# A change to a kernel

A Trainium2 kernel in Tile for eight cores. Each change is traced through the code before it is run; then its result is given, and at the end why.

## The inputs

From the reference program:

~~~python
D_MODEL = 1024
BATCH = 1
SEQ = 1024
DEPTH = 1
CHUNK = 64
Q_BLOCK = 128
SB_HEAD_DIM = 64
SB_HEADS = D_MODEL // 128
SB_WIDTH = SB_HEADS * SB_HEAD_DIM
SSM_WIDTH = D_MODEL // 2
SSM_GROUP = 16
SSM_GROUPS = SSM_WIDTH // SSM_GROUP
SSM_STATE = 64
N_MEM = 256
XA_HEADS = 4
XA_HEAD_DIM = D_MODEL // XA_HEADS
D_FF = 11 * D_MODEL // 4
CONV_WIDTH = 3
RMS_EPS = 1e-6
IN_WIDTH = 3 * SB_WIDTH + SSM_WIDTH + 2 * D_MODEL
kernel_name = "hybrid_stickbreak_s5_memxattn_convffn"
_drawn_inputs = setup_float32
def setup_float32(seed: int = 0) -> dict:
    key = jax.random.key(0)
    ks = jax.random.split(key, 32)
    L, D, G, P, C = DEPTH, D_MODEL, SSM_GROUPS, SSM_STATE, SSM_GROUP
    gain = lambda k: 1.0 + _normal(k, (L, D), 0.05)
    return {
        "x": _normal(ks[0], (BATCH, SEQ, D), 1.0),
        "mem": _normal(ks[1], (BATCH, N_MEM, D), 1.0),
        "norm_mix_pre": gain(ks[2]),
        "norm_mix_post": gain(ks[3]),
        "w_in": _normal(ks[4], (L, D, IN_WIDTH), D ** -0.5),
        "b_gate": _normal(ks[5], (L, 2 * D), 0.01),
        "ssm_a_re": -0.5 + _normal(ks[6], (L, G, P), 0.01),
        "ssm_a_im": jnp.pi * jnp.arange(P, dtype=jnp.float32)[None, None, :] + _normal(ks[7], (L, G, P), 0.01),
        "ssm_log_dt": jax.random.uniform(ks[8], (L, G), jnp.float32, math.log(1e-3), math.log(1e-1)),
        "ssm_b_re": _normal(ks[9], (L, G, P, C), (2 * C) ** -0.5),
        "ssm_b_im": _normal(ks[10], (L, G, P, C), (2 * C) ** -0.5),
        "ssm_c_re": _normal(ks[11], (L, G, C, P), (2 * P) ** -0.5),
        "ssm_c_im": _normal(ks[12], (L, G, C, P), (2 * P) ** -0.5),
        "ssm_d": _normal(ks[13], (L, SSM_WIDTH), 1.0),
        "ssm_w_glu": _normal(ks[14], (L, SSM_WIDTH, SSM_WIDTH), SSM_WIDTH ** -0.5),
        "ssm_b_glu": _normal(ks[15], (L, SSM_WIDTH), 0.01),
        "w_branch_attn": _normal(ks[16], (L, SB_WIDTH, D), SB_WIDTH ** -0.5),
        "w_branch_ssm": _normal(ks[17], (L, SSM_WIDTH, D), SSM_WIDTH ** -0.5),
        "w_out": _normal(ks[18], (L, D, D), D ** -0.5),
        "norm_xa_pre": gain(ks[19]),
        "norm_xa_post": gain(ks[20]),
        "norm_mem": gain(ks[21]),
        "xa_wq": _normal(ks[22], (L, D, D), D ** -0.5),
        "xa_wk": _normal(ks[23], (L, D, D), D ** -0.5),
        "xa_wv": _normal(ks[24], (L, D, D), D ** -0.5),
        "xa_wo": _normal(ks[25], (L, D, D), D ** -0.5),
        "norm_ffn_pre": gain(ks[26]),
        "norm_ffn_post": gain(ks[27]),
        "ffn_w_up": _normal(ks[28], (L, D, 2 * D_FF), D ** -0.5),
        "ffn_conv_w": _normal(ks[29], (L, CONV_WIDTH, 2 * D_FF), CONV_WIDTH ** -0.5),
        "ffn_conv_b": _normal(ks[30], (L, 2 * D_FF), 0.01),
        "ffn_w_down": _normal(ks[31], (L, D_FF, D), D_FF ** -0.5),
    }
def setup_float32(seed=0):
    import zlib
    import numpy as np
    out = dict(_drawn_inputs(seed))
    spreads = {}
    factors = {'b_gate': 8.0,
     'ssm_a_re': 64.0,
     'ssm_b_re': 3.708,
     'ssm_b_im': 3.676,
     'ssm_c_re': 3.647,
     'ssm_c_im': 3.682,
     'ssm_b_glu': 33.472,
     'ffn_conv_b': 7.978}
    for name, (base, spread) in spreads.items():
        noise = np.random.default_rng([zlib.crc32(name.encode()), seed]).standard_normal(out[name].shape)
        drawn = base * np.exp(spread * noise) if base else spread * noise
        out[name] = __import__('jax').numpy.asarray(drawn.astype(out[name].dtype))
    for name, factor in factors.items():
        out[name] = (out[name] * factor).astype(out[name].dtype)
    return out
def setup_inputs():
    return {k: jnp.asarray(v).astype(jnp.bfloat16) for k, v in setup_float32(0).items()}
~~~

## The kernel

This version passes the check below. Parts that the changes do not touch are left out, as marked.

~~~python
import numpy as np
import ml_dtypes
from concourse import mybir
import concourse.bass as bass
from concourse.libnrt import PhysicalAddress
from concourse.replica_groups import get_dma_mask_from_physical, logical_to_physical_core_id
AF = mybir.ActivationFunctionType
OP = mybir.AluOpType
BF = mybir.dt.bfloat16
F32 = mybir.dt.float32
AX = mybir.AxisListType
G8 = [list(range(8))]
EPS = 1e-6
MAGIC = 12582912.0
TWO_PI = 6.2831845
NT = 50 + 258
ARMS = 256
def input_shard_spec():
    a8 = ("core_a", "core_b", "hbm")
    ab = ("core_a", "core_b")
    return {
        "mem": (None, "hbm", None),
# ... lines 23 to 36 left out
def _bf16_consts():
    ident = np.eye(128, dtype=np.float32)
    kk = np.arange(128)[:, None]
    cc = np.arange(128)[None, :]
    negtri = -(kk >= cc).astype(np.float32)
    negones = -np.ones((128, 128), np.float32)
    mask = np.where(kk >= cc, -30000.0, 0.0).astype(np.float32)
    return np.concatenate([ident, negtri, negones, mask], axis=1).astype(ml_dtypes.bfloat16)
# ... lines 45 to 58 left out
def kernel(tc, ins, outs):
    nc = tc.nc
    V, A, PE, GP, SP = nc.vector, nc.scalar, nc.tensor, nc.gpsimd, nc.sync
# ... lines 62 to 64 left out
    K = 1024
    zones = {"misc": [0, 25 * K], "w": [25 * K, 84 * K], "mn": [84 * K, 116 * K],
             "work": [116 * K, 207 * K + 800], "ffn": [116 * K + 11264, 207 * K], "xr": [84 * K, 100 * K], "late": [0, 0]}
    with tc.sbuf_pool(name="S", bufs=1) as S, tc.psum_pool(name="P", bufs=1) as P:
        def T(zone, name, shape, dt=BF, at=None):
            n = 1
            for s in shape[1:]:
                n *= s
            n *= 4 if dt == F32 else 2
            n = (n + 31) // 32 * 32
            if at is None:
                at = zones[zone][0]
                zones[zone][0] += n
                assert zones[zone][0] <= zones[zone][1], (zone, name, zones[zone])
            return S.tile(list(shape), dt, name=name, offset=at)
        def MM(name="mm", shape=(128, 512), dt=F32):
            return P.tile(list(shape), dt, name=name, tag="mm", bufs=4)
        def TP(name="tp"):
            return P.tile([128, 1024], BF, name=name, tag="tp", bufs=2)
        def ACC(name="acc"):
            return P.tile([128, 512], F32, name=name, tag="acc", bufs=2)
        def mm(out, l, r, s, e):
            PE.matmul(out, l, r, start=s, stop=e)
        def fill(n, src):
            ps = ACC("warm")
            for i in range(n):
                mm(ps[:], src[:, 0:128], src[:, 0:512], True, True)
        def xchg(dst, src, rearrange=None, repeat=None, **kw):
            with tc.collective(replica_groups=G8, shared_outs=[dst[:]], sems=1) as cc:
                (r_,) = cc.sems
                if rearrange is not None:
                    n = cc.remote_dma_broadcast_einops(kw.pop("dview", dst[:]), src, remote_sem=r_, rearrange=rearrange, **kw)
                else:
                    n = cc.remote_dma_broadcast_einops(kw.pop("dview", dst[:]), src, remote_sem=r_, repeat=repeat)
                cc.wait_inc(r_, n, acquire=[dst[:]])
        cb = T("misc", "cb", [128, 512])
        ident, negtri, negones, maskm = [cb[:, i * 128:(i + 1) * 128] for i in range(4)]
# ... lines 102 to 108 left out
        ss = T("misc", "ss", [128, 48], F32)
        rs = T("misc", "rs", [128, 48], F32)
# ... lines 111 to 113 left out
        x2 = T("misc", "x2", [128, 1024])
        gB = [T("misc", f"gB{i}", [128, 1024]) for i in range(3)]
# ... lines 116 to 123 left out
        wup0 = zones["w"][0]
# ... lines 125 to 128 left out
        mn0 = zones["mn"][0]
        Mall = T("mn", "Mall", [128, 8, 8, 128], at=mn0)
        Nall = T("mn", "Nall", [128, 8, 1024], at=mn0 + 16 * K)
        xin = T("mn", "xin", [128, 8, 1024])
        junk = T("mn", "junk", [128, 1024])
# ... lines 134 to 140 left out
        hT = T("work", "hT", [128, 8, 1024])
        wup = T("work", "wup", [128, 8, 704], at=work0)
        rows_a = T("work", "rows_a", [16, 128])
        rows_c = T("work", "rows_c", [34, 128])
# ... lines 145 to 155 left out
        def rowsrc(ap):
            return ap.rearrange("(r c) -> r c", c=128)
        w_in = ins["w_in"][0].rearrange("(k p) n -> p k n", p=128)
        xsrc = ins["x"][0].rearrange("(i p) n -> p i n", p=128)
        for i in range(4):
            SP.dma_start(out=xin[:, 2 * i:2 * i + 2, :], in_=xsrc[:, 2 * i:2 * i + 2, :])
        A.dma_start(out=rows_a[8:12, :].rearrange("g (h p) -> g h p", h=2), in_=ins["ssm_a_re"][0].unsqueeze(1).to_broadcast([4, 2, 64]))
        A.dma_start(out=rows_a[12:16, :].rearrange("g (h p) -> g h p", h=2), in_=ins["ssm_a_im"][0].unsqueeze(1).to_broadcast([4, 2, 64]))
        A.dma_start(out=dtl[:], in_=ins["ssm_log_dt"][0:1, :].to_broadcast([128, 4]))
        A.dma_start(out=rows_a[0:8, :], in_=rowsrc(ins["norm_mix_pre"][0]))
# ... lines 166 to 195 left out
        for i, nm in enumerate(("norm_mix_post", "norm_xa_post", "norm_ffn_post")):
            SP.dma_start(out=gB[i][:], in_=ins[nm][0:1, :].to_broadcast([128, 1024]))
        cws = ins["ffn_conv_w"][0]
        cbs = ins["ffn_conv_b"][0].unsqueeze(0)
        for gv in range(2):
            c0 = 2816 * gv
            SP.dma_start(out=rows_b[0:3, 384 * gv:384 * gv + 352], in_=cws[:, bass.ds(pid * 352 + c0, 352)])
            SP.dma_start(out=rows_b[3:4, 384 * gv:384 * gv + 352], in_=cbs[:, bass.ds(pid * 352 + c0, 352)])
        def rstd(dst, src, eps=EPS):
            V.tensor_scalar(src, src, 1.0 / 1024, eps, OP.mult, OP.add)
            GP.tensor_tensor(dst, src, negh[:, 0:1], OP.pow)
        with tc.manual_schedule(engines={mybir.EngineType.Activation, mybir.EngineType.Pool}):
            fill(10, cb[:])
            tp = TP()
            PE.transpose(tp[:, 0:16], rows_a[:, :], ident[0:16, 0:16])
            V.tensor_copy(vec[:], tp[:, 0:16])
            g_mix = vec[:, 0:8]
            are, aim = vec[:, 8:12], vec[:, 12:16]
            def xnorm(i):
                xi = xin[:, i, :]
                if i in (0, 2, 4, 5, 7):
                    A.activation(junk[:], xi, AF.Square, accum_out=ss[:, i:i + 1])
                else:
                    V.tensor_tensor_reduce(junk2[:], xi, xi, 1.0, 0.0, OP.mult, OP.add, ss[:, i:i + 1])
                GP.tensor_scalar(ss[:, i:i + 1], ss[:, i:i + 1], 1.0 / 1024, EPS, OP.mult, OP.add)
                GP.tensor_tensor(rs[:, i:i + 1], ss[:, i:i + 1], negh[:, 0:1], OP.pow)
                V.tensor_scalar(xi, xi, rs[:, i:i + 1], None, OP.mult)
            def xtrans(g):
                for kp in range(4):
                    tp = TP()
                    tpv = tp[:].rearrange("p (b t) -> p b t", b=2)
                    for b in range(2):
                        for i in range(4):
                            PE.transpose(tpv[:, b, i * 128:(i + 1) * 128],
                                         xin[:, 4 * g + i, (2 * kp + b) * 128:(2 * kp + b + 1) * 128], ident)
                    for b in range(2):
                        k = 2 * kp + b
                        dst = hT[:, k, g * 512:(g + 1) * 512]
                        if b == 0:
                            A.activation(dst, tpv[:, b, :], AF.Copy, scale=g_mix[:, k:k + 1])
                        else:
                            V.tensor_scalar(dst, tpv[:, b, :], g_mix[:, k:k + 1], None, OP.mult)
            for i in range(8):
# ... lines 239 to 244 left out
            V.tensor_scalar(fr, fr, 1.0 / (2 * np.pi), None, OP.mult)
            V.tensor_scalar(tm, fr, MAGIC, -MAGIC, OP.add, OP.add)
            V.tensor_tensor(fr, fr, tm, OP.subtract)
            V.tensor_scalar(f8, fr, 8.0, None, OP.mult)
            V.tensor_scalar(tm, f8, MAGIC, -MAGIC, OP.add, OP.add)
            V.tensor_tensor(f8, f8, tm, OP.subtract)
            ph2 = T("work", "ph2", [128, 4, NT], F32)
            expo, off = cf[:, 0:50], cf[:, 50:100]
            jv = cf[:, 100:229]
            for g in range(4):
                V.scalar_tensor_tensor(ph[:, g, 0:50], expo, fr[:, g:g + 1], off, OP.mult, OP.add)
                V.tensor_scalar(ph[:, g, 50:179], jv, f8[:, g:g + 1], 0.25, OP.mult, OP.add)
                V.tensor_scalar(ph[:, g, 179:NT], jv, f8[:, g:g + 1], None, OP.mult)
            V.tensor_scalar(ph2[:], ph[:], MAGIC, -MAGIC, OP.add, OP.add)
            V.tensor_tensor(ph[:], ph[:], ph2[:], OP.subtract)
            tri = ph2
            tx = T("work", "tx", [128, 4, 50], F32)
            A.activation(r8, lr, AF.Exp, scale=8.0)
            for g in range(4):
                A.activation(mag[:, g, :], expo, AF.Exp, scale=lr[:, g:g + 1])
            xtrans(1)
            A.activation(junk[:], memt[:], AF.Square, accum_out=ss[:, 8:9])
            tp = TP()
            PE.transpose(tp[:, 0:34], rows_c[:, :], ident[0:34, 0:34])
            V.tensor_copy(vec2[:], tp[:, 0:34])
            g_xa, g_mem, g_ffn = [vec2[:, 8 * i:8 * i + 8] for i in range(3)]
            V.tensor_scalar(bhalf[:, 0:6], vec2[:, 24:30], 0.5, None, OP.mult)
            QT = T("work", "QT", [128, 1024])
            KT = T("work", "KT", [128, 1024])
# ... lines 274 to 277 left out
            for g in range(2):
                ps = MM("qk")
                for k in range(8):
                    mm(ps[:], wi[:, k, 0:2, :], hT[:, k, g * 512:(g + 1) * 512], k == 0, k == 7)
                A.activation(QT[0:64, g * 512:(g + 1) * 512], ps[0:64, :], AF.Copy, scale=0.125)
                V.tensor_copy(KT[0:64, g * 512:(g + 1) * 512], ps[64:128, :])
            A.activation(ph2[:], ph[:], AF.Sin, scale=TWO_PI)
            V.tensor_tensor(tx[:], tri[:, :, 0:50], mag[:], OP.mult)
            spo = {}
# ... lines 287 to 294 left out
            def zmm(ps, c, kb, w, stop):
                q0 = (c + 1) * 512 - w
                diag = kb >= 4 * c
                mm(ps[:, 0:w], KT[:, kb * 128:(kb + 1) * 128], QT[:, q0:q0 + w], True, stop and not diag)
                if diag:
                    mm(ps[:, 0:128], ident, maskm, False, stop)
            for (c, kb) in order:
                off_, w = spo[c, kb]
                ps = MM("z")
                zmm(ps, c, kb, w, True)
                A.activation(sp[:, off_:off_ + w], ps[:, 0:w], AF.Softplus)
            sso = {}
            o_ = 0
            for c in range(2):
                prev = None
                for kb in range(4 * c + 2, -1, -1):
# ... lines 311 to 313 left out
                    if prev is None:
                        sso[c, kb] = (sp, no, w)
                    else:
                        ptile, po, pw = prev
                        sso[c, kb] = (sps, o_, w)
                        d = sps[:, o_:o_ + w]
                        s_ = sp[:, no:no + nw]
                        V.tensor_tensor(d[:, w - pw:w], s_[:, w - pw:w], ptile[:, po:po + pw], OP.add)
                        if w > pw:
                            V.tensor_copy(d[:, 0:w - pw], s_[:, 0:w - pw])
                        o_ += w
                    prev = sso[c, kb]
            ps = MM("vv")
            for i in range(8):
                for k in range(8):
# ... lines 329 to 332 left out
            tb = T("work", "tb", [128, 512], F32)
            V.tensor_scalar(cre1, tx[:, :, 48], -1.0, None, OP.add)
            V.tensor_copy(cim1, tx[:, :, 49])
            V.tensor_tensor(den, are, are, OP.mult)
            V.tensor_tensor(t2, aim, aim, OP.mult)
            V.tensor_tensor(den, den, t2, OP.add)
            V.reciprocal(den, den)
            V.tensor_tensor(wre, cre1, are, OP.mult)
            V.tensor_tensor(t2, cim1, aim, OP.mult)
            V.tensor_tensor(wre, wre, t2, OP.add)
            V.tensor_tensor(wre, wre, den, OP.mult)
            V.tensor_tensor(wim, cim1, are, OP.mult)
# ... lines 345 to 355 left out
            V.tensor_tensor(tav, braw[:, 0], wimb, OP.mult)
            V.tensor_tensor(bw[:, 1], bw[:, 1], tav, OP.add)
            blp = T("work", "blp", [128, 4, 15, 16])
            bl2 = T("work", "bl2", [128, 4, 8, 16])
# ... lines 360 to 366 left out
            tp = TP()
            PE.transpose(tp[:, 0:64], craw[:, 0:2, :].rearrange("p a b -> p (a b)"), ident[0:64, 0:64])
            PE.transpose(tp[:, 64:128], craw[:, 2:4, :].rearrange("p a b -> p (a b)"), ident[0:64, 0:64])
            V.tensor_copy(ct[:].rearrange("p a g c -> p (a g c)"), tp[:, 0:128])
            V.tensor_copy(cr[0:64], ct[0:64, 0])
            V.tensor_scalar(cr[64:128], ct[64:128, 1], -1.0, None, OP.mult)
            def outer2(E, a_, b_, dst, ca, ia, cb_, ib):
                tav4 = a_[:].rearrange("p (g m c) -> p g m c", g=4, m=8)
                tbv4 = b_[:].rearrange("p (g m c) -> p g m c", g=4, m=8)
                for (tv, c__, ti) in ((tav4, ca, ia), (tbv4, cb_, ib)):
                    E.tensor_tensor(tv, c__.unsqueeze(2).to_broadcast([128, 4, 8, 16]),
                                    tx[:, :, 8 * ti:8 * ti + 8].unsqueeze(3).to_broadcast([128, 4, 8, 16]), OP.mult)
                E.tensor_tensor(dst, tav4, tbv4, OP.add)
            outer2(V, ta, tb, blp[:, :, 0:8, :], bw[:, 0], 1, bw[:, 1], 2)
            outer2(V, ta, tb, bl2[:], bw[:, 0], 0, bw[:, 1], 1)
# ... lines 382 to 385 left out
            for g in range(4):
                PE.transpose(tp[:, g * 128:(g + 1) * 128], blp[:, g, 0:8, :].rearrange("p m c -> p (m c)"), ident)
                PE.transpose(tp[:, (4 + g) * 128:(5 + g) * 128], bl2[:, g].rearrange("p m c -> p (m c)"), ident)
            V.tensor_copy(blT[:].rearrange("p a b -> p (a b)"), tp[:])
            tsb = T("work", "tsb", [128, 4, 128])
            ps = MM("Tps")
            for g in range(4):
                for t in range(8):
# ... lines 394 to 396 left out
            for g in range(4):
                V.scalar_tensor_tensor(tsb[:, g, :], ident, dcf[:, g:g + 1], ps[:, g * 128:(g + 1) * 128], OP.mult, OP.add)
            ups = MM("ups")
            for s in range(8):
                for k in range(8):
# ... lines 402 to 406 left out
            for g in range(4):
                PE.transpose(tp[:, g * 128:(g + 1) * 128], usb[:, g].rearrange("p s c -> p (s c)"), ident)
            V.tensor_copy(usT[:].rearrange("p a b -> p (a b)"), tp[:, 0:512])
            vps, wps = MM("vps"), MM("wps")
            for g in range(4):
                mm(vps[:, g * 128:(g + 1) * 128], blT[:, g, :], usT[:, g, :], True, True)
# ... lines 413 to 416 left out
            V.tensor_tensor(zb, wps[:].rearrange("p (g j) -> p g j", g=4), tri[:, :, 180:308], OP.mult)
            V.tensor_tensor(za, za, zb, OP.add)
            zz = T("work", "zz", [128, 4, 129], F32)
            GP.memset(zz[:, :, 0:1], 0.0)
            for g in range(4):
                V.tensor_tensor_scan(zz[:, g, 1:129], r8[:, g:g + 1].to_broadcast([128, 128]), za[:, g, :], 0.0, OP.mult, OP.add)
            zc = T("work", "zc", [128, 4, 128])
            zs = T("work", "zs", [128, 4, 128])
            V.tensor_tensor(zc[:], zz[:, :, 0:128], tri[:, :, 50:178], OP.mult)
            V.tensor_tensor(zs[:], zz[:, :, 0:128], tri[:, :, 179:307], OP.mult)
            yps = MM("yps")
            for g in range(4):
                o = yps[:, g * 128:(g + 1) * 128]
# ... lines 430 to 434 left out
            V.tensor_tensor(ta[:], ysb[:], ysb[:], OP.mult)
            V.tensor_scalar(ta[:], ta[:], 4 * 0.044715, 1.0, OP.mult, OP.add)
            V.tensor_tensor(ta[:], ta[:], ysb[:], OP.mult)
            rstd(rs[:, 8:9], ss[:, 8:9])
            V.tensor_scalar(memt[:], memt[:], rs[:, 8:9], None, OP.mult)
            mT = T("work", "mT", [128, 8, 128])
            tp = TP()
            for k in range(8):
                PE.transpose(tp[:, k * 128:(k + 1) * 128], memt[:, k * 128:(k + 1) * 128], ident)
            V.tensor_tensor(mT[:], tp[:].rearrange("p (k t) -> p k t", k=8), g_mem.unsqueeze(2).to_broadcast([128, 8, 128]), OP.mult)
            for kt in range(4):
# ... lines 446 to 448 left out
            for s in range(2):
                for g in range(2):
                    ps = MM("gps")
                    for k in range(8):
                        mm(ps[:], wg[:, k, s, :], hT[:, k, g * 512:(g + 1) * 512], k == 0, k == 7)
                    A.activation(graw[:, s, g * 512:(g + 1) * 512], ps[:], AF.Identity, scale=0.5, bias=bhalf[:, 4 + s:5 + s])
            for gv in range(2):
                SP.dma_start(out=wup[:, :, gv * 352:gv * 352 + 352],
# ... lines 457 to 460 left out
            pat = dict(rearrange="R (k a) (S f) -> S R a k f", sizes=dict(a=16))
            gyo = tc.collective(replica_groups=G8, shared_outs=[gates[:], yall[:], oall[:]], sems=3)
            cc = gyo.__enter__()
            oTv = oT[:].rearrange("p (r h i) -> p h r i", h=2, i=64)
            for c in range(2):
                oacc = ACC("oacc")
                for n_, kb in enumerate(range(0, 4 * c + 4)):
                    off_, w = spo[c, kb]
                    ps = MM("z2")
                    zmm(ps, c, kb, w, False)
                    last = (c, kb) not in sso
# ... lines 472 to 479 left out
                if c == 0:
# ... lines 481 to 483 left out
                    n_g = cc.remote_dma_broadcast_einops(gates[:].rearrange("p r s i -> p r (s i)"), gsb[:].rearrange("p r s i -> p (r s i)"),
                                                         remote_sem=cc.sems[0], rearrange="R p (S f) -> S p R f")
                    A.activation(tb[:], ta[:], AF.Tanh, scale=2 * 0.7978845608028654)
                    for g in range(4):
                        gsl_ = slice(g * 128, (g + 1) * 128)
                        V.scalar_tensor_tensor(yg[:, :, g, :], tb[:, gsl_].rearrange("p (t c) -> p t c", t=8), 1.0,
                                               ysb[:, gsl_].rearrange("p (t c) -> p t c", t=8), OP.add, OP.mult)
                    tp = TP()
                    for q in range(4):
                        PE.transpose(tp[:, q * 128:(q + 1) * 128], yg[:, 2 * q:2 * q + 2].rearrange("p t g c -> p (t g c)"), ident)
                    yv = yT[:].rearrange("p (r h j q t) -> p h t q r j", h=2, j=8, q=4, t=2)
                    for t_ in range(2):
                        for h in range(2):
                            V.tensor_copy(yv[:, h, t_], tp[t_ * 64:t_ * 64 + 64, 0:512].rearrange("p (q h r j) -> p h q r j", q=4, h=2, j=8)[:, h])
                    n_y = cc.remote_dma_broadcast_einops(yall[:].rearrange_multi_partition("(r a) k f -> r a k f", a=16), yT[:], remote_sem=cc.sems[1], **pat)
            n_o = cc.remote_dma_broadcast_einops(oall[:].rearrange_multi_partition("(r a) k f -> r a k f", a=16), oT[:], remote_sem=cc.sems[2], **pat)
            cc.wait_inc(cc.sems[1], n_y, acquire=[yall[:]])
            cc.wait_inc(cc.sems[0], n_g, acquire=[gates[:]])
            cc.wait_inc(cc.sems[2], n_o, acquire=[oall[:]])
            gyo.__exit__(None, None, None)
            wqT = T("xr", "wqT", [128, 2, 8, 128])
            for e in range(2):
                tp = TP()
                for k in range(8):
                    PE.transpose(tp[:, k * 128:(k + 1) * 128], wq[:, k, e * 128:(e + 1) * 128], ident)
                V.tensor_copy(wqT[:, e].rearrange("p k d -> p (k d)"), tp[:])
            def kv(i, w_):
                ps = MM("kv")
                for e in range(2):
                    o = ps[:, e * 128:(e + 1) * 128]
                    for k in range(8):
                        mm(o, w_[:, k, e * 128:(e + 1) * 128], mT[:, k, :], k == 0, k == 7)
                V.tensor_copy(kT[:, 2 * i:2 * i + 2].rearrange("p a b -> p (a b)"), ps[:, 0:256])
# ... lines 517 to 520 left out
            for h in range(2):
                ps = MM("msl")
                for k4 in range(4):
                    k = 4 * h + k4
# ... lines 525 to 527 left out
                V.tensor_tensor(msl[:, 4 * h:4 * h + 4, :], ps[:].rearrange("p (k t) -> p k t", k=4),
                                small[:, 52 + 4 * h:56 + 4 * h].unsqueeze(2).to_broadcast([128, 4, 128]), OP.mult)
            mn_cc = tc.collective(replica_groups=G8, shared_outs=[Mall[:], Nall[:]], sems=2)
            cc_mn = mn_cc.__enter__()
            n_m = cc_mn.remote_dma_broadcast_einops(Mall[:].rearrange("p r k m -> p r (k m)"), msl[:].rearrange("p k m -> p (k m)"), remote_sem=cc_mn.sems[0], repeat="R p f -> S p R f")
            SP.dma_start(out=wdn[:, 0:2, :], in_=ins["ffn_w_down"][0, 0:256].rearrange("(k p) n -> p k n", p=128))
            SP.dma_start(out=wdn[0:96, 2, :], in_=ins["ffn_w_down"][0, 256:352])
            tp = TP()
            for b in range(6):
                PE.transpose(tp[:, 4 * b:4 * b + 4], rows_b[:, b * 128:(b + 1) * 128], ident[0:4, 0:4])
            V.tensor_copy(cw[:], tp[:, 0:24])
            fz = "ffn"
            th = T(fz, "th", [128, 4, 128])
            yh = T(fz, "yh", [128, 4, 128])
            osm = T(fz, "osm", [128, 4, 128])
            mgs = T(fz, "mgs", [128, 8, 128])
            mga = T(fz, "mga", [128, 8, 128])
            V.tensor_scalar(yh[:], yall[:], 0.5, None, OP.mult)
            gps_ = MM("glu")
            for b in range(4):
                for kt in range(4):
                    mm(gps_[:, b * 128:(b + 1) * 128], wglp[:, kt, b, :], yall[:, kt, :], kt == 0, kt == 3)
            kv(1, wv)
            for h in range(2):
                ps = MM("nsl")
                mm(ps[:], kT[:, 2, :], wo[:, 0, h * 512:(h + 1) * 512], True, False)
                mm(ps[:], kT[:, 3, :], wo[:, 1, h * 512:(h + 1) * 512], False, True)
                V.tensor_copy(nsl[:, h * 512:(h + 1) * 512], ps[:])
            n_n = cc_mn.remote_dma_broadcast_einops(Nall[:], nsl[:], remote_sem=cc_mn.sems[1], repeat="R p f -> S p R f")
            for b in range(4):
                A.activation(th[:, b, :], gps_[:, b * 128:(b + 1) * 128], AF.Tanh, scale=0.5, bias=bhalf[:, b:b + 1])
            for k in range(8):
                A.activation(wup[:, k, :], wup[:, k, :], AF.Copy, scale=g_ffn[:, k:k + 1])
            V.scalar_tensor_tensor(osm[:].rearrange("p a b -> p (a b)"), th[:].rearrange("p a b -> p (a b)"), 1.0,
                                   yh[:].rearrange("p a b -> p (a b)"), OP.add, OP.mult)
            for (w_, src, dst, s) in ((wbs, osm, mgs, 1), (wba, oall, mga, 0)):
                for h in range(2):
                    ps = MM("br")
                    for b in range(4):
                        for kt in range(4):
                            mm(ps[:, b * 128:(b + 1) * 128], w_[:, kt, (4 * h + b) * 128:(4 * h + b + 1) * 128],
                               src[:, kt, :], kt == 0, kt == 3)
                    sl = slice(4 * h, 4 * h + 4)
                    V.scalar_tensor_tensor(dst[:, sl, :], gates[:, sl, s, :], 1.0, ps[:].rearrange("p (b t) -> p b t", b=4), OP.add, OP.mult)
                    if s == 0:
                        V.tensor_tensor(mga[:, sl, :], mga[:, sl, :], mgs[:, sl, :], OP.add)
            jk = [T(fz, f"jk{i}", [128, 512]) for i in range(2)]
            gf = [T(fz, f"gf{i}", [128, 512]) for i in range(2)]
            def half(t, h):
                return t[:, h * 512:(h + 1) * 512]
            def tree(s4, t2, rows, n, eps, dst):
                if n == 4:
                    V.tensor_tensor(t2[rows, 0:1], s4[rows, 0:1], s4[rows, 1:2], OP.add)
                    V.tensor_scalar(t2[rows, 1:2], s4[rows, 2:3], t2[rows, 0:1], eps, OP.add, OP.add)
                else:
                    V.tensor_scalar(t2[rows, 1:2], s4[rows, 0:1], eps, None, OP.add)
                V.tensor_tensor(s4[rows, n - 1:n], s4[rows, n - 1:n], t2[rows, 1:2], OP.add)
                GP.tensor_tensor(dst, s4[rows, n - 1:n], negh[rows, 0:1], OP.pow)
            def post(accp, res, gb, dst, si, rows=slice(0, 128), eps=EPS):
                s4, t2 = ss[:, si:si + 4], ss[:, si + 4:si + 6]
                for q in range(4):
                    h, o = divmod(q, 2)
                    A.activation(jk[h][rows, o * 256:o * 256 + 256], accp[q][rows, 0:256], AF.Square, scale=1.0 / 32, accum_out=s4[rows, q:q + 1])
                    V.tensor_tensor(gf[h][rows, o * 256:o * 256 + 256], accp[q][rows, 0:256], gb[rows, q * 256:(q + 1) * 256], OP.mult)
                r_ = rs[rows, si:si + 1]
                tree(s4, t2, rows, 4, eps, r_)
                for h in range(2):
                    V.scalar_tensor_tensor(dst[rows, h * 512:(h + 1) * 512], gf[h][rows, :], r_, res[rows, h * 512:(h + 1) * 512], OP.mult, OP.add)
            ALL = slice(0, 128)
            def presq(xn, si):
                s4, t2 = ss[:, si:si + 4], ss[:, si + 4:si + 6]
                for h in range(2):
                    A.activation(jk[h][:], half(xn, h), AF.Square, scale=1.0 / 32, accum_out=s4[:, h:h + 1])
                tree(s4, t2, ALL, 2, EPS, rs[:, si:si + 1])
                return rs[:, si:si + 1]
            macc = [MM("macc") for q in range(4)]
            for q in range(4):
                for k in range(8):
                    mm(macc[q][:, 0:256], mga[:, k, :], wout[:, k, q * 256:(q + 1) * 256], k == 0, k == 7)
            fill(7, mga[:].rearrange("p k t -> p (k t)"))
            post(macc, xown, gB[0], x1, 10, eps=4 * EPS)
            h2T = T(fz, "h2T", [128, 8, 128])
            tp = TP()
            for k in range(8):
                PE.transpose(tp[:, k * 128:(k + 1) * 128], x1[:, k * 128:(k + 1) * 128], ident)
                if k == 3:
                    A.activation(h2T[:, 0:4, :].rearrange("p k t -> p (k t)"), tp[:, 0:512], AF.Copy)
            V.tensor_copy(h2T[:, 4:8, :].rearrange("p k t -> p (k t)"), tp[:, 512:1024])
            rs2 = presq(x1, 16)
            cc_mn.wait_inc(cc_mn.sems[0], n_m, acquire=[Mall[:]])
            pexp = T(fz, "pexp", [128, 8, 128])
            pT = T(fz, "pT", [128, 8, 128])
            nmx, nb, sm = sm2[:, 0:4], sm2[:, 4:8], sm2[:, 8:12]
            for hh_ in range(2):
                ps = MM("sc")
                for k in range(8):
                    mm(ps[:], h2T[:, k, :], Mall[:, 4 * hh_:4 * hh_ + 4, k, :], k == 0, k == 7)
                hs = slice(2 * hh_, 2 * hh_ + 2)
                V.tensor_reduce(nmx[:, hs], ps[:].rearrange("p (h m) -> p h m", h=2), AX.X, OP.max, negate=True)
                V.tensor_scalar(nb[:, hs], nmx[:, hs], rs2, None, OP.mult)
                for q in range(2):
                    hd = 2 * hh_ + q
                    A.activation(pexp[:, 2 * hd:2 * hd + 2, :].rearrange("p a b -> p (a b)"), ps[:, q * 256:(q + 1) * 256], AF.Exp,
                                 bias=nb[:, hd:hd + 1], scale=rs2, accum_out=sm[:, hd:hd + 1])
                V.reciprocal(sm[:, hs], sm[:, hs])
                for q in range(2):
# ... lines 634 to 637 left out
                for b in range(4):
                    PE.transpose(tp[:, b * 128:(b + 1) * 128], pexp[:, 4 * hh_ + b, :], ident)
                V.tensor_copy(pT[:, 4 * hh_:4 * hh_ + 4, :].rearrange("p a b -> p (a b)"), tp[:, 0:512])
            cc_mn.wait_inc(cc_mn.sems[1], n_n, acquire=[Nall[:]])
            mn_cc.__exit__(None, None, None)
            xacc = [MM("xacc") for q in range(4)]
            for q in range(4):
                for k in range(8):
                    mm(xacc[q][:, 0:256], pT[:, k, :], Nall[:, k, q * 256:(q + 1) * 256], k == 0, k == 7)
            fill(14, pT[:].rearrange("p k t -> p (k t)"))
            post(xacc, x1, gB[1], x2, 22)
            rs3 = presq(x2, 28)
            h3h = T(fz, "h3h", [128, 1024])
            h3T = [T(fz, f"h3T{j}", [128, 2, 128]) for j in range(4)]
            h3a = [T(fz, f"h3a{j}", [128, 8, 2, 128]) for j in range(4)]
            for h in range(2):
                V.tensor_scalar(half(h3h, h), half(x2, h), rs3, None, OP.mult)
                tp = TP()
                for k in range(4 * h, 4 * h + 4):
                    PE.transpose(tp[:, (k % 4) * 128:(k % 4 + 1) * 128], h3h[:, k * 128:(k + 1) * 128], ident)
                for j in range(2):
                    if h == 0:
                        V.tensor_copy(h3T[j][:].rearrange("p e t -> p (e t)"), tp[:, j * 256:j * 256 + 256])
                    else:
                        A.activation(h3T[2 + j][:].rearrange("p e t -> p (e t)"), tp[:, j * 256:j * 256 + 256], AF.Copy)
            fill(6, h3h[:])
            with tc.collective(replica_groups=G8, shared_outs=[h3a[j][:] for j in range(4)], sems=4) as cc:
                ns = []
                for j in range(4):
                    ns.append(cc.remote_dma_broadcast_einops(h3a[j][:].rearrange("p r e t -> p r (e t)"), h3T[j][:].rearrange("p e t -> p (e t)"),
                                                             remote_sem=cc.sems[j], repeat="R p f -> S p R f"))
                for j in range(4):
                    cc.wait_inc(cc.sems[j], ns[j], acquire=[h3a[j][:]])
            rowsb = [128, 128, 96]
            U = [T(fz, f"U{b}", [128, 1026]) for b in range(6)]
            act = T(fz, "act", [128, 3, 1024])
            cc_ = [T(fz, f"cc{b}", [128, 512]) for b in range(6)]
            t1_ = [T(fz, f"t1{b}", [128, 512]) for b in range(2)]
            t0_ = [T(fz, f"t0{b}", [128, 512]) for b in range(2)]
            for b in range(6):
                A.activation(U[b][:, 0:2], ident[:, 0:2], AF.Copy, scale=0.0)
            og = T("ffn", "og", [128, 8, 1024], at=mn0)
            for r in range(8):
                A.activation(og[:, r, :], gB[0][:], AF.Copy, scale=0.0)
            bo = [0, 1, 2, 3, 4, 5]
            def wcol(b):
                gv, j = divmod(b, 3)
                return gv * 352 + j * 128, rowsb[j]
            for h in range(2):
                pss = {}
                if h == 0:
                    for n_, b in enumerate(bo):
                        pss[b] = (MM("up") if n_ < 4 else ACC("upa"))[:]
                    for k in range(8):
                        for b in bo:
                            c0, m = wcol(b)
                            mm(pss[b][0:m, :], wup[:, k, c0:c0 + m], h3a[k // 2][:, :, k % 2, 0:64], k == 0, k == 7)
                for n_, b in enumerate(bo):
                    c0, m = wcol(b)
                    gv, j = divmod(b, 3)
                    if h == 1:
                        pss[b] = MM("up")[:]
                        for k in range(8):
                            mm(pss[b][0:m, :], wup[:, k, c0:c0 + m], h3a[k // 2][:, :, k % 2, 64:128], k == 0, k == 7)
                    p_ = pss[b][0:m, :]
                    def wc(t):
                        return cw[0:m, 4 * b + t:4 * b + t + 1]
                    u_ = U[b]
                    cc = cc_[b][0:m, :]
                    t1, t0 = t1_[n_ % 2][0:m, :], t0_[n_ % 2][0:m, :]
                    A.activation(u_[0:m, 2 + 512 * h:514 + 512 * h], p_, AF.Copy)
                    A.activation(cc, p_, AF.Identity, scale=wc(2), bias=wc(3))
                    V.tensor_scalar(t1, u_[0:m, 1 + 512 * h:513 + 512 * h], wc(1), None, OP.mult)
                    V.tensor_scalar(t0, u_[0:m, 512 * h:512 + 512 * h], wc(0), None, OP.mult)
                    V.tensor_tensor(t1, t1, t0, OP.add)
                    V.tensor_tensor(cc, cc, t1, OP.add)
                    if 1 <= n_ <= 3:
                        cg = cc_[n_ - 1][0:rowsb[n_ - 1], :]
                        A.activation(cg, cg, AF.Gelu_apprx_tanh)
                    if gv == 1:
                        V.tensor_tensor(act[0:m, j, 512 * h:512 * h + 512], cc_[j][0:m, :], cc, OP.mult)
            fin = T("ffn", "fin", [128, 1024])
            part = [[T(fz, f"pt{h}{q}", [128, 8, 4, 64], at=None if (h, q) == (1, 1) else wup0 + 6144 + (2 * h + q) * 4096) for q in range(2)] for h in range(2)]
            recv = [[T("ffn", f"rc{h}{q}", [128, 8, 4, 64], at=mn0 + 16 * K + (2 * h + q) * 4 * K) for q in range(2)] for h in range(2)]
            def down(h, q):
                for b4 in range(4):
                    b = 4 * q + b4
                    ps = MM("dn") if h == 0 else ACC("dn")
                    for j in range(3):
                        m = rowsb[j]
                        mm(ps[:], wdn[0:m, j, b * 128:(b + 1) * 128], act[0:m, j, 512 * h:512 * h + 512], j == 0, j == 2)
                    dst = part[h][q][:, :, b4, :]
                    pv = ps[:].rearrange("p (s i) -> p s i", i=64)
                    if b % 2 == 0:
                        A.activation(dst, pv, AF.Copy)
                    else:
                        V.tensor_copy(dst, pv)
            def send(cc, h, q):
                return cc.remote_dma_broadcast_einops(recv[h][q][:].rearrange("p r b i -> p r (b i)"), part[h][q][:].rearrange("p s b i -> p (s b i)"),
                                                      remote_sem=cc.sems[2 * h + q], rearrange="R p (S f) -> S p R f")
            def sums(h):
                rows = slice(64 * h, 64 * h + 64)
                fa = [MM("facc") for q in range(4)]
                for q in range(2):
                    V.tensor_tensor(recv[h][q][:, 0:4], recv[h][q][:, 0:4], recv[h][q][:, 4:8], OP.add)
                    for b4 in range(4):
                        b = 4 * q + b4
                        for r in range(4):
                            mm(fa[b // 2][rows, (b % 2) * 128:(b % 2) * 128 + 128], recv[h][q][:, r, b4, :], ident, r == 0, r == 3)
                return fa
            def final(h, fa):
                post(fa, x2, gB[2], fin, 34 + 6 * h, rows=slice(64 * h, 64 * h + 64))
            def chip_phys(arm, r):
                base = arm.logical - arm.logical % 8
                return logical_to_physical_core_id(base + r, arm.node_id_4) % 128
            def p2p(cc, h, waits):
                rows = slice(64 * h, 64 * h + 64)
                for arm in tc.SwitchCoreId([mybir.EngineType.Pool], n=ARMS):
                    dst = chip_phys(arm, 0)
                    pa = PhysicalAddress.from_phys(dst, node_id=arm.node_id_4)
                    me = arm.logical % 8
                    total = sum(get_dma_mask_from_physical(chip_phys(arm, r), dst).bit_count() for r in range(8))
                    if me == 0 and 0 in waits and h == 1:
                        cc.wait_inc(cc.sems[4], total, acquire=[og[0:64]])
                    cc.remote_dma(og[rows, me, :], fin[rows, :], remote_sem=cc.sems[4 + h], pid=pa.pnc, routing_id=pa.rid,
                                  dma_engine_mask=get_dma_mask_from_physical(arm.pa.phys, dst))
                    if me == 0 and 1 in waits:
                        cc.wait_inc(cc.sems[5], total, acquire=[og[64:128]])
            def store(h):
                SP.dma_start(out=outs[0][0, 512 * h:512 * h + 512].rearrange("(r p) n -> p r n", p=64), in_=og[64 * h:64 * h + 64])
            with tc.collective(replica_groups=G8, shared_outs=[recv[h][q][:] for h in range(2) for q in range(2)] + [og[:]], sems=6) as cc:
                ns = {}
                for q in range(2):
                    down(0, q)
                    ns[0, q] = send(cc, 0, q)
                down(1, 0)
                ns[1, 0] = send(cc, 1, 0)
                for q in range(2):
                    cc.wait_inc(cc.sems[q], ns[0, q], acquire=[recv[0][q][:]])
                fa0 = sums(0)
                down(1, 1)
                ns[1, 1] = send(cc, 1, 1)
                cc.wait_inc(cc.sems[2], ns[1, 0], acquire=[recv[1][0][:]])
                final(0, fa0)
                cc.wait_inc(cc.sems[3], ns[1, 1], acquire=[recv[1][1][:]])
                p2p(cc, 0, ())
                final(1, sums(1))
                p2p(cc, 1, (0, 1))
                store(0)
                store(1)
~~~

## The check

Each version is built for the chip and then run in the instruction-level simulator with its race detector on. The run must end, and the outputs must be finite and agree with the reference within bounds. A version can fail by a data race, a semaphore race, a deadlock, NaN or inf, wrong values, a read of memory that it has not written, or a refusal by the build. The simulator fills memory that was never written with NaN and refuses most reads of bytes that still belong to an earlier tile. Tile gives a tile its slot at its first write; tiles of one tag take their slots in the order in which the code first writes them, while other ready work may be reordered; a deadlock over slots is found when the kernel is built.

## Change 1, to the kernel above

~~~diff
--- before.py
+++ after.py
@@ -716,12 +716,15 @@
                         A.activation(cg, cg, AF.Gelu_apprx_tanh)
                     if gv == 1:
                         V.tensor_tensor(act[0:m, j, 512 * h:512 * h + 512], cc_[j][0:m, :], cc, OP.mult)
+        with tc.manual_schedule(engines={mybir.EngineType.Activation, mybir.EngineType.Pool, mybir.EngineType.DVE, mybir.EngineType.PE}):
             fin = T("ffn", "fin", [128, 1024])
-            part = [[T(fz, f"pt{h}{q}", [128, 8, 4, 64], at=None if (h, q) == (1, 1) else wup0 + 6144 + (2 * h + q) * 4096) for q in range(2)] for h in range(2)]
-            recv = [[T("ffn", f"rc{h}{q}", [128, 8, 4, 64], at=mn0 + 16 * K + (2 * h + q) * 4 * K) for q in range(2)] for h in range(2)]
-            def down(h, q):
-                for b4 in range(4):
-                    b = 4 * q + b4
+            PIECES = [[(0, 4), (4, 4)], [(0, 6), (6, 2)]]
+            po = [[wup0 + 6144, None], [wup0 + 6144 + 4096, wup0 + 6144 + 10240]]
+            part = [[T(fz, f"pt{h}{q}", [128, 8, PIECES[h][q][1], 64], at=po[h][q]) for q in range(2)] for h in range(2)]
+            recv = [[T("ffn", f"rc{h}{q}", [128, 8, PIECES[h][q][1], 64], at=mn0 + 16 * K + h * 8 * K + PIECES[h][q][0] * K) for q in range(2)] for h in range(2)]
+            def down(h, q, lo, n):
+                for b4 in range(lo, lo + n):
+                    b = PIECES[h][q][0] + b4
                     ps = MM("dn") if h == 0 else ACC("dn")
                     for j in range(3):
                         m = rowsb[j]
@@ -735,18 +738,31 @@
             def send(cc, h, q):
                 return cc.remote_dma_broadcast_einops(recv[h][q][:].rearrange("p r b i -> p r (b i)"), part[h][q][:].rearrange("p s b i -> p (s b i)"),
                                                       remote_sem=cc.sems[2 * h + q], rearrange="R p (S f) -> S p R f")
-            def sums(h):
+            fa = {}
+            def presum(h, q):
+                V.tensor_tensor(recv[h][q][:, 0:4], recv[h][q][:, 0:4], recv[h][q][:, 4:8], OP.add)
+            def psum(h, q):
                 rows = slice(64 * h, 64 * h + 64)
-                fa = [MM("facc") for q in range(4)]
-                for q in range(2):
-                    V.tensor_tensor(recv[h][q][:, 0:4], recv[h][q][:, 0:4], recv[h][q][:, 4:8], OP.add)
-                    for b4 in range(4):
-                        b = 4 * q + b4
-                        for r in range(4):
-                            mm(fa[b // 2][rows, (b % 2) * 128:(b % 2) * 128 + 128], recv[h][q][:, r, b4, :], ident, r == 0, r == 3)
-                return fa
-            def final(h, fa):
-                post(fa, x2, gB[2], fin, 34 + 6 * h, rows=slice(64 * h, 64 * h + 64))
+                b0, n = PIECES[h][q]
+                for b4 in range(n):
+                    b = b0 + b4
+                    if b % 2 == 0:
+                        fa[h, b // 2] = MM("facc")
+                    for r in range(4):
+                        mm(fa[h, b // 2][rows, (b % 2) * 128:(b % 2) * 128 + 128], recv[h][q][:, r, b4, :], ident, r == 0, r == 3)
+            def quarter(h, q):
+                rows = slice(64 * h, 64 * h + 64)
+                hh, o = divmod(q, 2)
+                si = 34 + 6 * h
+                A.activation(jk[hh][rows, o * 256:o * 256 + 256], fa[h, q][rows, 0:256], AF.Square, scale=1.0 / 32, accum_out=ss[rows, si + q:si + q + 1])
+                V.tensor_tensor(gf[hh][rows, o * 256:o * 256 + 256], fa[h, q][rows, 0:256], gB[2][rows, q * 256:(q + 1) * 256], OP.mult)
+            def final(h):
+                rows = slice(64 * h, 64 * h + 64)
+                si = 34 + 6 * h
+                r_ = rs[rows, si:si + 1]
+                tree(ss[:, si:si + 4], ss[:, si + 4:si + 6], rows, 4, EPS, r_)
+                for hh in range(2):
+                    V.scalar_tensor_tensor(fin[rows, hh * 512:(hh + 1) * 512], gf[hh][rows, :], r_, x2[rows, hh * 512:(hh + 1) * 512], OP.mult, OP.add)
             def chip_phys(arm, r):
                 base = arm.logical - arm.logical % 8
                 return logical_to_physical_core_id(base + r, arm.node_id_4) % 128
@@ -767,21 +783,39 @@
                 SP.dma_start(out=outs[0][0, 512 * h:512 * h + 512].rearrange("(r p) n -> p r n", p=64), in_=og[64 * h:64 * h + 64])
             with tc.collective(replica_groups=G8, shared_outs=[recv[h][q][:] for h in range(2) for q in range(2)] + [og[:]], sems=6) as cc:
                 ns = {}
-                for q in range(2):
-                    down(0, q)
-                    ns[0, q] = send(cc, 0, q)
-                down(1, 0)
+                def wait(h, q):
+                    cc.wait_inc(cc.sems[2 * h + q], ns[h, q], acquire=[recv[h][q][:]])
+                down(0, 0, 0, 4)
+                ns[0, 0] = send(cc, 0, 0)
+                down(0, 1, 0, 4)
+                ns[0, 1] = send(cc, 0, 1)
+                down(1, 0, 0, 2)
+                wait(0, 0)
+                presum(0, 0)
+                psum(0, 0)
+                down(1, 0, 2, 2)
+                quarter(0, 0)
+                quarter(0, 1)
+                wait(0, 1)
+                presum(0, 1)
+                down(1, 0, 4, 2)
                 ns[1, 0] = send(cc, 1, 0)
-                for q in range(2):
-                    cc.wait_inc(cc.sems[q], ns[0, q], acquire=[recv[0][q][:]])
-                fa0 = sums(0)
-                down(1, 1)
+                psum(0, 1)
+                down(1, 1, 0, 2)
                 ns[1, 1] = send(cc, 1, 1)
-                cc.wait_inc(cc.sems[2], ns[1, 0], acquire=[recv[1][0][:]])
-                final(0, fa0)
-                cc.wait_inc(cc.sems[3], ns[1, 1], acquire=[recv[1][1][:]])
+                quarter(0, 2)
+                quarter(0, 3)
+                final(0)
                 p2p(cc, 0, ())
-                final(1, sums(1))
+                wait(1, 0)
+                presum(1, 0)
+                psum(1, 0)
+                wait(1, 1)
+                presum(1, 1)
+                psum(1, 1)
+                for q in range(4):
+                    quarter(1, q)
+                final(1)
                 p2p(cc, 1, (0, 1))
                 store(0)
                 store(1)
~~~

### Trace

1. The hunks in order.
 - A second `tc.manual_schedule` opens at the outer indent, now with DVE and PE beside Activation and Pool.
 - `PIECES` splits half 1 as blocks 0–5 and 6–7. `po`, `part` and `recv` get new offsets and shapes.
 - `down` takes `lo, n`.
 - `sums` becomes `presum` and `psum`, with accumulators in the dict `fa` (tag mm). `post` becomes `quarter` and `final`, using `jk`, `gf`, `ss`, `rs`.
 - The body is reordered: sends, waits on `sems[0..3]`, then `p2p` on `sems[4]` and `sems[5]`.

2. Do the `part` tiles overlap, or grow past the old extent? A tile of n blocks takes 8·n·64·2 = 1024·n bytes.
 - `part[0][0]` covers wup0+6144 to +10240.
 - `part[1][0]` starts at wup0+10240 and takes 6144, to +16384.
 - `part[1][1]` starts at wup0+16384 and takes 2048, to +18432.
 - `part[0][1]` has `at=None` and takes 4096 in "ffn".
 The old code placed three 4096-byte tiles over +6144 to +18432 and one 4096-byte tile in "ffn". Extent and zone growth are equal, so the zone assert sees the same total. What originally lies above wup0 is in omitted lines, but the byte range used there is unchanged.

3. Do the `recv` tiles overlap?
 - Half 0: mn0+16K and mn0+20K, 4K each.
 - Half 1: `h * 8 * K + PIECES[h][q][0] * K` gives mn0+24K with 6K, then mn0+30K with 2K, ending at mn0+32K.
 `og` occupies mn0 to mn0+16K. The receivers cover exactly the old 16 KiB over `Nall`, whose last readers, the `xacc` matmuls, come before h3's exchange. All four remain in `shared_outs`.

4. Are all eight blocks computed, sent and summed once? For h=0, `down(0, 0, 0, 4)` gives b 0–3 and `down(0, 1, 0, 4)` gives b 4–7. For h=1, `down(1,0,·)` with lo 0, 2, 4 and n 2 gives b 0–5, and `down(1, 1, 0, 2)` gives b 6–7. The destination is `part[h][q][:, :, b4, :]` with b4 local: 0–5, then 0–1, within shapes 6 and 2. Each send follows its last `down`: `send(cc, 1, 0)` comes after lo=4. No unwritten column leaves the core.

5. Does the send pattern still match on both sides? `"R p (S f) -> S p R f"` has S=8 and f=n·64: 256, 256, 384 and 128 elements. The receiver view `p r (b i)` has the same f. The 256-byte row of the last piece is a legal transfer; the Trainium skill makes short runs a speed matter. The expected counts `ns[h, q]` come from each call.

6. Semaphore by semaphore: `cc.sems[2 * h + q]` is 0, 1, 2, 3 for both `send` and `wait`. Each is sent once and waited once with its own count. `p2p` uses 4 and 5, and its text is unchanged. Could moving `p2p(cc, 0, ())` before `wait(1, 0)` mix increments? Different semaphores are involved, so no wait can be met by the other's increments.

7. Could the Pool order, with its waits, lock cores together? Pool's communication order, as the code writes it, is send00, send01, wait00, wait01, send10, send11, the `pow` of final 0, p2p0, wait10, wait11, the second `pow`, p2p1.
 - wait00 needs every core's send00, which needs local `down(0,0)`.
 - send10 needs `down(1,0,4,2)`, which follows wait00 on PE and wait01 on DVE, both already met.
 - send11 needs `down(1,1,0,2)` after `psum(0,1)`, hence wait01.
 - wait10 and wait11 come after both sends on every core.
 No wait stands ahead of a send that a peer needs to get past that same wait.

8. Does a fixed PE, ACT and DVE order close a cycle over slots? Tag acc has 2 slots.
 - `down(1,0,0,2)`: blocks 0 and 1 fill both. ACT copies 0 and DVE copies 1, both before `presum(0,0)` in DVE order.
 - `down(1,0,2,2)`: blocks 2 and 3 reuse them. ACT's copy of 2 and DVE's copy of 3 precede `quarter(0, 0)`.
 - `down(1,0,4,2)`: block 4 follows the copy of 2. DVE's copy of 5 follows `presum(0,1)`, which needs only wait01 and no PE work.
 - `down(1,1)`: blocks 6 and 7 follow the copies of 4 and 5.

9. Tag mm has 4 slots. Half 0's `dn` tiles take two rounds, each freed by a copy earlier in ACT or DVE order. `fa[0,0]` and `fa[0,1]` follow dn 0–3's successors dn 4 and 5; `fa[0,2]` and `fa[0,3]` follow dn 6 and 7. `fa[1,0]` needs `fa[0,0]` released by `quarter(0, 0)`, and `fa[1,3]` needs `quarter(0, 3)`. All quarters of half 0 are written before `psum(1, 0)` and need only psum(0,·). The order is acyclic.

10. Are the PSUM groups intact? `if b % 2 == 0: fa[h, b // 2] = MM("facc")`. Piece (1,0) creates `fa[1,0..2]` at b=0, 2, 4, and piece (1,1) creates `fa[1,3]` at b=6. No bank is split over two pieces, since every piece starts even. Within a bank, columns 0–127 finish at r=3 before `start` for columns 128–255 clears the bits. By the Trainium skill's PSUM page, clearing touches bits and not data, so the finished sum stays. `quarter` reads only columns 0:256, all written.

11. Could a `quarter` read collide with PE or with the other reader? ACT and DVE both read `fa[h, q]`. PE at that time writes other tiles, whose banks differ since each slot is a bank; the two reads of one tile are dependencies that Tile serializes. The removed block list (`post`) had the same pair of reads.

12. Are `quarter` and `final` equal to `post`? `si` is 34 or 40; statistics go to columns si to si+3, `tree` uses si+4 and si+5, ending at 45 of 48. `scale=1.0 / 32` squares to 1/1024, and EPS is passed as before. `tree(ss[:, si:si + 4], ss[:, si + 4:si + 6], rows, 4, EPS, r_)` matches the signature. `accum_out` is addressed directly as `ss[rows, si + q:si + q + 1]`, the same cell. All four squares precede `final`. Rows of half 1 are partitions 64–127, so `jk`, `gf` and `fin` are disjoint from those `p2p` may still be reading.

13. Is `presum` safe in place? It follows the wait that acquires `recv[h][q]`. It adds r 4–7 into r 0–3, then PE sums r 0–3: eight cores once each. Both inputs start at partition 0, so the quadrant hazard does not arise.

14. Early `p2p(0)`: are `og` zeros on core 0 ordered before remote rows arrive? They are ACT copies written earlier than the `down(0,0)` copies, and every sender has passed wait00, which needs core 0's send00 with ACT-copied data. ACT is strict FIFO per the Trainium skill, and `og` is in `shared_outs`. `store` follows the waits with `acquire=[og[0:64]]` and `[og[64:128]]`, unchanged.

15. Names across the new `with`: `jk`, `gf`, `tree`, `act`, `wdn`, `rowsb`, `fz`, `mn0` and `wup0` are function locals and survive the first block's end. The new `wait` closes over the `cc` of the last collective, which is not rebound inside.

16. No fault was found. The riskiest new access is `fa[1, q]` reusing mm slots under a fixed PE order while ACT and DVE still read half 0. It is closed by `quarter(0, 2)` and `quarter(0, 3)` standing before `psum(1, 0)`. The remaining doubt is how the builder handles two successive manual blocks. The forecast is that it passes.

Verdict before the run: it passes the check (chance of passing: 84 in 100).

### Result

The version passed the check.

## Why change 1 passed

A near version deadlocked:

~~~text
concourse.bass_interp.DeadlockException: Deadlock detected!
Tile pt10_1603 (needed by I-1657, InstActivation from kernel.py::735) is waiting for a slot of tag 'offset=80896 bytes=6144 bufs=1 align_bytes=32' of pool 'S' (bufs=1); live tiles on the bytes of that tag's free slots: og_1396.
If tiles on the same bytes must be live at the same time, give one of them other bytes, for example with offset= or a larger ring window.
Core 0, ins I-1664, InstTensorTensor from kernel.py::743 deadlocked waiting for instruction I-1662, InstTensorCopy from kernel.py::737 to start in instruction I-1664
[cut]
~~~

From that version to this one:

~~~diff
--- before.py
+++ after.py
@@ -720,5 +720,5 @@
             fin = T("ffn", "fin", [128, 1024])
             PIECES = [[(0, 4), (4, 4)], [(0, 6), (6, 2)]]
-            po = [[wup0 + 6144, wup0 + 6144 + 4096], [wup0 + 6144 + 8192, None]]
+            po = [[wup0 + 6144, None], [wup0 + 6144 + 4096, wup0 + 6144 + 10240]]
             part = [[T(fz, f"pt{h}{q}", [128, 8, PIECES[h][q][1], 64], at=po[h][q]) for q in range(2)] for h in range(2)]
             recv = [[T("ffn", f"rc{h}{q}", [128, 8, PIECES[h][q][1], 64], at=mn0 + 16 * K + h * 8 * K + PIECES[h][q][0] * K) for q in range(2)] for h in range(2)]
~~~

The easiest place to break was the byte layout of `part`, fixed by `po = [[wup0 + 6144, None], [wup0 + 6144 + 4096, wup0 + 6144 + 10240]]`. The near version put `part[1][0]` at `wup0 + 6144 + 8192`. The message gives this tile offset 80896 and 6144 bytes, so wup0 is 66560 and the tile ends at 87040. `og` starts at mn0 = 84·1024 = 86016, so 1024 bytes overlap.

`og` is already live, because the loop `A.activation(og[:, r, :], gB[0][:], AF.Copy, scale=0.0)` writes it earlier, and it is released only after `store`. `store` depends on sums of the data that pt10 carries, so the first write to pt10 (I-1657) waits for ever. I-1664, an InstTensorTensor, likely `presum`, waits behind I-1662, likely the odd-block copy.

In the passing version the 6144-byte tile covers 76800 to 82944 and the 2048-byte tile 82944 to 84992, which is 1024 bytes below `og`; the 4096-byte tile goes to "ffn", where the old version also put one. The rule, from the message: tiles on the same bytes must not need to be live together. The deadlock is found while building, so no program of the near version reaches a chip.

The trace in hindsight. The deciding step is 2: its extents (+6144 to +18432, equal to the old ones) are right. It closed by equality with the old layout; the message now supplies wup0 = 66560, so the end is 84992 against `og` at 86016.

Step 7 is false in "Pool's communication order ... wait00, wait01": these `wait_inc` calls lack `block_collective=True`, so they execute nothing and hold no engine; later accesses to the acquired `recv` tiles wait. Its PE and DVE dependencies still hold. Step 14's "every sender has passed wait00" holds for the same reason only through data: `fin` of half 0 comes from `presum(0, 0)`, which reads the acquired `recv[0][0]`.

Step 8 leaves something out in "needs only wait01 and no PE work": in the fixed DVE order `presum(0,1)` stands behind `quarter(0, 0)` and `quarter(0, 1)`, which read what PE wrote in `psum(0, 0)`. That PE work comes before `down(1, 0, 4, 2)`, so there is still no cycle.

Step 11 is false in "The removed block list (`post`)": `post` stays; `sums` and the `final` that called it were replaced. Step 1 has the same slip in "`post` becomes `quarter` and `final`", and its "waits on `sems[0..3]`, then `p2p`" is not the order of the code, where `p2p(cc, 0, ())` stands before `wait(1, 0)`.

Step 16 ranks the `fa` slots riskiest, while the near version broke on SBUF bytes. Its doubt over two manual blocks is settled by the pass.

To carry over. When pieces of fixed-offset tiles change size, recompute every start and end in bytes against the next live tile, since explicit `at=` offsets skip the zone assert; an overlap with a tile released only later in the same dependency chain is a slot deadlock.
